# A change to a kernel

A Trainium2 kernel in Tile for eight cores. Each change is traced through the code before it is run; then its result is given, and at the end why.

## The inputs

From the reference program:

~~~python
D_MODEL = 1024
BATCH = 1
SEQ = 1024
DEPTH = 1
CHUNK = 64
SGU_BLOCK = 128
SGU_WIDTH = D_MODEL
SGU_GROUPS = 8
SGU_GROUP_DIM = SGU_WIDTH // SGU_GROUPS
RWKV_HEAD = 64
RWKV_WIDTH = D_MODEL
RWKV_HEADS = RWKV_WIDTH // RWKV_HEAD
DECAY_LORA = max(32, int(round(1.8 * D_MODEL ** 0.5 / 32)) * 32)
ICLR_LORA = max(32, int(round(1.8 * D_MODEL ** 0.5 / 32)) * 32)
GATE_LORA = max(32, int(round(0.6 * D_MODEL ** 0.8 / 32)) * 32)
D_FF = int(round(8 * D_MODEL / 3 / 128)) * 128
CONV_WIDTH = 3
LN_EPS = 1e-5
GN_EPS = 64e-5
ALPHA = (2.0 * DEPTH) ** 0.25
BETA = (8.0 * DEPTH) ** -0.25
SHIFT_W = 3 * RWKV_WIDTH + DECAY_LORA + ICLR_LORA + GATE_LORA
IN_COLS = 2 * SGU_WIDTH + SHIFT_W + 2 * D_MODEL
IN_SPLITS = [SGU_WIDTH, 2 * SGU_WIDTH, 2 * SGU_WIDTH + SHIFT_W]
RWKV_SPLITS = [RWKV_WIDTH, 2 * RWKV_WIDTH, 3 * RWKV_WIDTH, 3 * RWKV_WIDTH + DECAY_LORA,
               3 * RWKV_WIDTH + DECAY_LORA + ICLR_LORA]
_first_inputs = setup_float32
~~~

The reference program's inputs, by name, type and shape, before any split over the cores:

~~~text
x: bfloat16 [1, 1024, 1024]
ln_in_g: bfloat16 [1024]
ln_in_b: bfloat16 [1024]
w_in: bfloat16 [1, 1024, 7456]
b_gate: bfloat16 [1, 2048]
mu_shift: bfloat16 [1, 3360]
sgu_ln_g: bfloat16 [1, 1024]
sgu_ln_b: bfloat16 [1, 1024]
w_s: bfloat16 [1, 8, 128, 128]
b_s: bfloat16 [1, 8, 128]
w0: bfloat16 [1, 1024]
w2: bfloat16 [1, 64, 1024]
a0: bfloat16 [1, 1024]
a2: bfloat16 [1, 64, 1024]
g2: bfloat16 [1, 160, 1024]
k_k: bfloat16 [1, 1024]
k_a: bfloat16 [1, 1024]
r_k: bfloat16 [1, 16, 64]
lnx_g: bfloat16 [1, 1024]
lnx_b: bfloat16 [1, 1024]
w_o: bfloat16 [1, 1024, 1024]
ln1_g: bfloat16 [1, 1024]
ln1_b: bfloat16 [1, 1024]
w_up: bfloat16 [1, 1024, 5376]
conv_w: bfloat16 [1, 3, 2688]
conv_b: bfloat16 [1, 2688]
w_down: bfloat16 [1, 2688, 1024]
ln2_g: bfloat16 [1, 1024]
ln2_b: bfloat16 [1, 1024]
~~~

## The kernel

This version passes the check below. Parts that the changes do not touch are left out, as marked.

~~~python
# ... lines 1 to 3 stand in the diff
BF = mybir.dt.bfloat16
AF = mybir.ActivationFunctionType
ALU = mybir.AluOpType
ALPHA = 2.0 ** 0.25
LN_EPS = 1e-5
GN_EPS = 64e-5
CDEC = 0.6065306597126334
ALL8 = ("core_a", "core_b", "hbm")
NF = 21
DFF = 2688
def input_shard_spec():
    s = {k: (None, ALL8) for k in ("sgu_ln_g", "sgu_ln_b", "w0", "a0", "k_k", "k_a", "lnx_g", "lnx_b")}
    s.update({k: (None, None, ALL8) for k in ("w2", "a2", "g2")})
    s["w_s"] = (None, ALL8, None, None)
# ... lines 18 to 23 stand in the diff
    V, A, G, P, S = nc.vector, nc.scalar, nc.gpsimd, nc.tensor, nc.sync
    groups = [list(range(8))]
    pid_s = S.partition_id()
    def load(o, i):
        return S.dma_start(out=o, in_=i if isinstance(i, bass.AP) else i[tuple(slice(None) for _ in i.shape)])
    import contextlib
    es = contextlib.ExitStack()
    with es:
        cst = es.enter_context(tc.sbuf_pool(name="cst", bufs=1))
        pj = es.enter_context(tc.psum_pool(name="pj", bufs=3))
        pr = es.enter_context(tc.psum_pool(name="pr", bufs=3))
        pz = es.enter_context(tc.psum_pool(name="pz", bufs=2))
        late = es.enter_context(tc.sbuf_pool(name="late", bufs=1))
        ph1 = contextlib.ExitStack()
        wts = ph1.enter_context(tc.sbuf_pool(name="wts", bufs=1))
        per = ph1.enter_context(tc.sbuf_pool(name="per", bufs=1))
        tmp = ph1.enter_context(tc.sbuf_pool(name="tmp", bufs=2))
        def PJ(dt=F32, shape=(128, 512)):
            return pj.tile(list(shape), dt, name="pjt", tag="pj")
        def PR(dt=F32, shape=(128, 512)):
            return pr.tile(list(shape), dt, name="prt", tag="pr")
        def PZ(shape=(128, 64)):
            return pz.tile(list(shape), F32, name="pzt", tag="pz")
        x2 = ins["x"][0]
# ... lines 48 to 68 stand in the diff
        load(pA[5:6, 0:32], ins["mu_shift"][:, 3328:3360])
# ... lines 70 to 110 stand in the diff
            load(dst, src.broadcast_to([128, 1024]))
# ... lines 112 to 186 stand in the diff
                V.bn_stats(st[:, q, :], src[:, q * 512:(q + 1) * 512])
            mv_ = pool.tile([128, 2], F32, name=pfx + "mv")
            V.bn_aggr(mv_[:], st[:].rearrange("p a b -> p (a b)"))
            rs = pool.tile([128, 1], F32, name=pfx + "rs")
# ... lines 191 to 212 stand in the diff
            for k in range(8):
                P.matmul(ps[0:m, :], lhsT=w(k), rhs=xT[:, k, hf * T5:(hf + 1) * T5], start=k == 0, stop=k == 7)
            return ps
        last = {}
        def shift_mix(nm, w, i, hf, m=128):
            ps = proj(w, hf, m)
            o = tmp.tile([128, T5], BF, name="mx_" + nm)
            A.activation(o[0:m, :], ps[0:m, :], AF.Identity, scale=dv[0:m, i:i + 1])
            V.scalar_tensor_tensor(o[0:m, 1:T5], ps[0:m, 0:T5 - 1], pcol[0:m, i:i + 1], o[0:m, 1:T5], op0=ALU.mult, op1=ALU.add)
            if hf == 0:
                lt = per.tile([128, 1], F32, name="lt_" + nm)
                V.tensor_scalar(lt[0:m, :], ps[0:m, T5 - 1:T5], pcol[0:m, i:i + 1], None, op0=ALU.mult)
                last[nm] = lt
            else:
                V.tensor_tensor(o[0:m, 0:1], o[0:m, 0:1], last[nm][0:m, :], op=ALU.add)
            return o
        def c3(t):
            return t.rearrange("p (n t) -> p n t", t=64)
        def blk2(ps, n, lhs, rhs, start=True, stop=True):
            for h in range(2):
                sl = slice(64 * h, 64 * h + 64)
                P.matmul(ps(sl), lhsT=lhs(sl), rhs=rhs(sl), start=start, stop=stop, tile_position=(64 * h, 64 * h))
        Zt = per.tile([128, 17, 64], BF, name="Zt")
        V.memset(Zt[:, 0, :], 0.0)
# ... lines 237 to 276 stand in the diff
            V.tensor_scalar(kr[:], kx[:], C(7), None, op0=ALU.mult)
            sq = tmp.tile([128, T5], BF, name="sq", tag="s", bufs=14)
            A.activation(sq[:], kr[:], AF.Square)
            pss = PZ()
            for n in range(8):
                blk2(lambda s: pss[s, n:n + 1], n, lambda s: sq[s, n * 64:(n + 1) * 64], lambda s: ones1[s, 0:1])
            gam = tmp.tile([128, 8], F32, name="gam")
            V.tensor_scalar(gam[:], pss[:, 0:8], 1e-24, None, op0=ALU.max)
            V.reciprocal(gam[:], gam[:])
            gn = tmp.tile([128, 8], BF, name="gn")
            V.tensor_scalar(gn[:], gam[:], -1.0, None, op0=ALU.mult)
            mg = tmp.tile([128, 8, 2, 64], BF, name="mg", tag="big", bufs=12)
            for e in range(2):
                G.tensor_tensor(mg[:, :, e, :], bc_t(msk[:, e, :]), bc_n(gn[:]), op=ALU.mult)
            AR = tmp.tile([128, 8, 2, 64], BF, name="AR", tag="big", bufs=12)
            V.tensor_tensor(AR[:, :, 0, :], c3(kr[:]), c3(E0[:]), op=ALU.mult)
            ic = tmp.tile([128, T5], BF, name="ic", tag="s", bufs=14)
            V.tensor_scalar(ic[:], tha[:], 0.5, 0.5, op0=ALU.mult, op1=ALU.add)
            be = tmp.tile([128, T5], BF, name="be")
            V.tensor_tensor(be[:], kr[:], ic[:], op=ALU.mult)
            V.tensor_tensor(be[:], be[:], E2[:], op=ALU.mult)
            kf = tmp.tile([128, T5], BF, name="kf", tag="s", bufs=14)
            V.tensor_scalar(kf[:], tha[:], D(7), D(8), op0=ALU.mult, op1=ALU.add)
            kh = tmp.tile([128, T5], BF, name="kh")
# ... lines 301 to 309 stand in the diff
                for q in range(2):
                    ps = PR()
                    for n4 in range(4):
                        n = q * 4 + n4
                        blk2(lambda s: ps[s, n4 * 128:(n4 + 1) * 128], n, lambda s: st_[s, n * 64:(n + 1) * 64], lambda s: AR[s, n, :, :])
# ... lines 315 to 321 stand in the diff
                for n in range(8):
                    blk2(lambda s: ps[s, n * 64:(n + 1) * 64], n, lambda s: src(s, n), lambda s: rhs[s, :])
                return ps
            Rr = tmp.tile([128, 8, 128], BF, name="Rr", tag="big", bufs=12)
            ps = tok(lambda s, n: AR[s, n, 0, :], id64, "a")
            A.activation(Rr[:, :, 0:64], c3(ps[:]), AF.Copy)
            Bt = tmp.tile([128, 8, 64], BF, name="Bt")
            ps = tok(lambda s, n: be[s, n * 64:(n + 1) * 64], id64, "b")
            V.tensor_tensor(Bt[:], c3(ps[:]), bc_n(gn[:]), op=ALU.mult)
            Kt = tmp.tile([128, 8, 64], BF, name="Kt")
            ps = tok(lambda s, n: kt[s, n * 64:(n + 1) * 64], id64, "k")
            A.activation(Kt[:], c3(ps[:]), AF.Copy)
            Vt = tmp.tile([128, 8, 64], BF, name="Vt")
            ps = tok(lambda s, n: vx[s, n * 64:(n + 1) * 64], cmat, "v")
            A.activation(Vt[:], c3(ps[:]), AF.Copy)
            L = tmp.tile([128, 8, 64], BF, name="L")
            ps = tok(lambda s, n: QA[s, n, 0, :], id64, "l")
            A.activation(L[:], c3(ps[:]), AF.Copy)
            ps = PR()
            for n in range(8):
                blk2(lambda s: ps[s, n * 64:(n + 1) * 64], n, lambda s: NA[s, n, 0, :], lambda s: Vt[s, n, :])
# ... lines 343 to 349 stand in the diff
            for l in range(1, 6):
                W = tmp.tile([128, 8, 64], BF, name="W%d" % (l % 2), tag="s", bufs=14)
                ps = PR()
                for n in range(8):
                    blk2(lambda s: ps[s, n * 64:(n + 1) * 64], n, lambda s: L[s, n, :], lambda s: Tt[s, n, :])
                V.tensor_tensor(W[:], c3(ps[:]), bc_t(moff[:, l, :]), op=ALU.mult)
# ... lines 356 to 363 stand in the diff
                    for n in range(8):
                        o_ = lambda s: ps[s, n * 64:(n + 1) * 64]
                        blk2(o_, n, lambda s: W[s, n, :], lambda s: Tm[s, n, :], True, False)
                        blk2(o_, n, lambda s: id64[s, :], lambda s: Tm[s, n, :], False, True)
                    A.activation(Tm2[:], c3(ps[:]), AF.Copy)
                    Tm = Tm2
                Tt = Tt2
            X = tmp.tile([128, 8, 128], BF, name="X", tag="big", bufs=12)
            for q in range(2):
                ps = PR()
                for n4 in range(4):
                    n = q * 4 + n4
                    blk2(lambda s: ps[s, n4 * 128:(n4 + 1) * 128], n, lambda s: Tt[s, n, :], lambda s: Rr[s, n, :])
                A.activation(X[:, q * 4:(q + 1) * 4, :], ps[:].rearrange("p (n e) -> p n e", n=4), AF.Copy)
# ... lines 378 to 385 stand in the diff
                blk2(lambda s: ps[s, n * 64:(n + 1) * 64], n, lambda s: X[s, n, 0:64], lambda s: QA[s, n, 1, :])
            V.tensor_tensor(RA[:], c3(ps[:]), AR[:, :, 1, :], op=ALU.add)
            for n in range(8):
                g = hf * 8 + n
                if g == 15:
                    break
                ps = PZ()
                o_ = lambda s: ps[s, 0:64]
# ... lines 394 to 400 stand in the diff
                blk2(o_, n, lambda s: X[s, n, 64:128], lambda s: QA[s, n, 1, :], True, False)
                blk2(o_, n, lambda s: Vt[s, n, :], lambda s: NA[s, n, 1, :], False, False)
                blk2(o_, n, lambda s: Zt[s, hf * 8 + n, :], lambda s: RA[s, n, :], False, True)
            y = tmp.tile([128, T5], BF, name="y", tag="s", bufs=14)
            A.activation(y[:], psy[:], AF.Copy)
            ysq = tmp.tile([128, T5], BF, name="ysq", tag="s", bufs=14)
            V.tensor_tensor(ysq[:], y[:], y[:], op=ALU.mult)
            psv = PZ()
            for n in range(8):
                blk2(lambda s: psv[s, n:n + 1], n, lambda s: ysq[s, n * 64:(n + 1) * 64], lambda s: ones1[s, 0:1])
            rsd = tmp.tile([128, 8], F32, name="rsd")
# ... lines 412 to 438 stand in the diff
            gg = tmp.tile([128, T5], BF, name="gg", tag="s", bufs=14)
            V.scalar_tensor_tensor(gg[:], tgb[:], 1.0, psg[:], op0=ALU.add, op1=ALU.mult)
            V.tensor_tensor(mixT[:, t0:t0 + T5], y[:], gg[:], op=ALU.mult)
        def sgu_v(hf):
            for q in range(1):
                ps = PJ()
                for b in range(4):
                    blk = hf * 4 + b
                    for k in range(8):
                        P.matmul(ps[:, b * 128:(b + 1) * 128], lhsT=xT[:, k, blk * 128:(blk + 1) * 128], rhs=wp["sv"][:, k, :], start=k == 0, stop=k == 7)
                A.activation(sgv[:, hf * 4:(hf + 1) * 4, :].rearrange("p a b -> p (a b)"), ps[:], AF.Gelu)
                for b in range(4):
                    V.bn_stats(stv[:, hf * 4 + b, :], sgv[:, hf * 4 + b, :])
        def sgu_half(hf, rsv, mvv):
            t0 = hf * T5
            pu = proj(lambda k: wp["u"][:, k, :], hf)
            ug = tmp.tile([128, T5], BF, name="ug", tag="s", bufs=14)
            A.activation(ug[:], pu[:], AF.Gelu)
            pga = proj(lambda k: wp["ga"][:, k, :], hf)
            tga = tmp.tile([128, T5], BF, name="tga", tag="s", bufs=14)
            A.activation(tga[:], pga[:], AF.Tanh, scale=0.5, bias=D(9))
            psz = PJ()
            for b in range(4):
# ... lines 462 to 468 stand in the diff
            V.scalar_tensor_tensor(zz[:], tga[:], 1.0, zz[:], op0=ALU.add, op1=ALU.mult)
            return zz
        wsT = per.tile([128, 128], BF, name="wsT")
        Cz = per.tile([128, 128], F32, name="Cz")
        def sgu_consts():
            ps = PR(BF, (128, 128))
            P.transpose(ps[:], wsr[:], ident[:])
            V.tensor_copy(wsT[:], ps[:])
            V.memset(wsT[64:128, 0:64], 0.0)
            ps = PR(F32, (128, 128))
            P.matmul(ps[:], lhsT=sgb[:], rhs=wsT[:], start=True, stop=False)
# ... lines 480 to 491 stand in the diff
            inc = cc.remote_dma_broadcast_einops(rst[:], stv[:].rearrange("p a b -> p (a b)"), remote_sem=recv, repeat="R p f -> S p R f")
            cc.wait_inc(recv, inc, acquire=[rst[:]])
        mvv = per.tile([128, 8, 2], F32, name="mvv")
        for b in range(8):
            V.bn_aggr(mvv[:, b, :], rst[:, :, b * 6:(b + 1) * 6])
# ... lines 497 to 505 stand in the diff
        G.tensor_tensor(xa[:], xa[:], lnb0[:, 0, :], op=ALU.mult)
        G.tensor_tensor(xa[:], xa[:], lnb0[:, 1, :], op=ALU.add)
        mk = cst.tile([128, 8, 128], BF, name="mk")
        with tc.collective(replica_groups=groups, shared_outs=[mk[:]], sems=1) as cc:
            (recv,) = cc.sems
            inc = cc.remote_dma_broadcast_einops(mk[:], mixT[:].rearrange("p (s f) -> p s f", s=8), remote_sem=recv, rearrange="R p s f -> s p R f")
            cc.wait_inc(recv, inc, acquire=[mk[:]])
        ph1.close()
        per = es.enter_context(tc.sbuf_pool(name="per2", bufs=1, reuse_waits="tile"))
        for c in range(4, 7):
# ... lines 516 to 523 stand in the diff
        tmp = es.enter_context(tc.sbuf_pool(name="tmp2", bufs=3))
        h1 = per.tile([128, 1024], F32, name="h1", tag="hh")
        for c in range(2):
            ps = PJ()
            for k in range(8):
                P.matmul(ps[:], lhsT=mk[:, k, :], rhs=wo[:, k, c * 512:(c + 1) * 512], start=k == 0, stop=k == 7)
            V.scalar_tensor_tensor(h1[:, c * 512:(c + 1) * 512], xa[:, c * 512:(c + 1) * 512], ALPHA, ps[:], op0=ALU.mult, op1=ALU.add)
        mv1, rs1 = ln_stats(h1[:], per, "l1")
        x1n = per.tile([128, 1024], BF, name="x1n")
        V.tensor_scalar(x1n[:], h1[:], mv1[:, 0:1], rs1[:], op0=ALU.subtract, op1=ALU.mult)
        x1T = per.tile([128, 8, 130], BF, name="x1T")
        for q in range(2):
            ps = PR(BF)
            for k4 in range(4):
                k = q * 4 + k4
                P.transpose(ps[:, k4 * 128:(k4 + 1) * 128], x1n[:, k * 128:(k + 1) * 128], ident[:])
            for k4 in range(4):
                k = q * 4 + k4
                if k % 2 == 0:
                    A.activation(x1T[:, k, 2:130], ps[:, k4 * 128:(k4 + 1) * 128], AF.Identity, scale=C(33 + k), bias=C(41 + k))
                else:
                    V.tensor_scalar(x1T[:, k, 2:130], ps[:, k4 * 128:(k4 + 1) * 128], C(33 + k), C(41 + k), op0=ALU.mult, op1=ALU.add)
        hs = per.tile([128, 16], BF, name="hs")
        V.tensor_copy(hs[:].rearrange("p (k t) -> p k t", k=8), x1T[:, :, 128:130])
        hr = per.tile([128, 9, 16], BF, name="hr")
        V.memset(hr[:, 0, :], 0.0)
        with tc.collective(replica_groups=groups, shared_outs=[hr[:, 1:9, :]], sems=1) as cc:
            (recv,) = cc.sems
            inc = cc.remote_dma_broadcast_einops(hr[:, 1:9, :], hs[:], remote_sem=recv, repeat="R p f -> S p R f")
            cc.wait_inc(recv, inc, acquire=[hr[:, 1:9, :]])
        pid_v = V.partition_id()
        V.tensor_copy(x1T[:, :, 0:2], hr[:, bass.ds(pid_v, 1), :].rearrange("p o (k t) -> p (o k) t", k=8))
        x1r = per.tile([128, 1024], F32, name="x1r")
        G.tensor_tensor(x1r[:], x1n[:], lnbc[:, 0, :], op=ALU.mult)
        G.tensor_tensor(x1r[:], x1r[:], lnbc[:, 1, :], op=ALU.add)
        vT = per.tile([128, NF, 128], BF, name="vT")
        hT = per.tile([128, NF, 128], BF, name="hT")
        W_ = lambda i, f: pcb[:, i * NF + f:i * NF + f + 1]
# ... lines 562 to 564 left out
        def val(f):
            ps = PR(F32, (128, 128))
            for k in range(8):
                P.matmul(ps[:], lhsT=wsl(1, f, k), rhs=x1T[:, k, 2:130], start=k == 0, stop=k == 7)
            A.activation(vT[:, f, :], ps[:], AF.Copy)
        def gate(f):
            ps = PJ(F32, (128, 130))
            for k in range(8):
                P.matmul(ps[:], lhsT=wsl(0, f, k), rhs=x1T[:, k, :], start=k == 0, stop=k == 7)
            t = tmp.tile([128, 128], F32, name="cv")
            A.activation(t[:], ps[:, 2:130], AF.Identity, scale=W_(2, f), bias=W_(3, f))
            V.scalar_tensor_tensor(t[:], ps[:, 1:129], W_(1, f), t[:], op0=ALU.mult, op1=ALU.add)
            V.scalar_tensor_tensor(t[:], ps[:, 0:128], W_(0, f), t[:], op0=ALU.mult, op1=ALU.add)
# ... lines 578 to 599 left out
        with tc.collective(replica_groups=groups, shared_outs=[yall[:]], sems=1) as cc:
            (recv,) = cc.sems
            inc = cc.remote_dma_broadcast_einops(yall[:], yo[:], remote_sem=recv, repeat="R p f -> S p R f")
            cc.wait_inc(recv, inc, acquire=[yall[:]])
        S.dma_start(out=out[0].rearrange("(r p) f -> p r f", p=128), in_=yall[:])
~~~

## The check

Each version is built for the chip and then run in the instruction-level simulator with its race detector on. The run must end, and the outputs must be finite and agree with the reference within bounds. A version can fail by a data race, a semaphore race, a deadlock, NaN or inf, wrong values, a read of memory that it has not written, or a refusal by the build. The simulator fills memory that was never written with NaN and refuses most reads of bytes that still belong to an earlier tile. Tile gives a tile its slot at its first write; tiles of one tag take their slots in the order in which the code first writes them, while other ready work may be reordered; a deadlock over slots is found when the kernel is built.

## Change 1, to the kernel above

~~~diff
--- before.py
+++ after.py
@@ -1,3 +1,5 @@
+import numpy as np
+import ml_dtypes
 from concourse import mybir
 import concourse.bass as bass
 F32 = mybir.dt.float32
@@ -18,6 +20,22 @@
     s["b_s"] = (None, ALL8, None)
     s["r_k"] = (None, ALL8, None)
     return s
+def _tables():
+    i = np.arange(128)
+    p, t = i[:, None], i[None, :]
+    same = (p // 64) == (t // 64)
+    s64, t64 = p % 64, np.arange(64)[None, :]
+    cols = [
+        same & (p <= t), same & (p < t),
+        s64 < t64, s64 <= t64,
+        s64 == t64,
+        same,
+        (s64 == t64) - 1.0 / 64,
+    ]
+    for l in range(6):
+        cols.append(((s64 >> (l + 1)) == (t64 >> (l + 1))) & (((s64 >> l) & 1) == 0) & (((t64 >> l) & 1) == 1))
+    cols = [np.broadcast_to(np.asarray(c, dtype=np.float32), (128, c.shape[1])) for c in cols]
+    return np.ascontiguousarray(np.concatenate(cols, 1)).astype(ml_dtypes.bfloat16)
 def kernel(tc, ins, outs):
     nc = tc.nc
     out = outs[0]
@@ -48,21 +66,30 @@
         xall = [tmp.tile([128, 1024], BF, name="xb", tag="big", bufs=12) for _ in range(8)]
         pA = cst.tile([128, 128], BF, name="pA")
         pB = cst.tile([128, 128], BF, name="pB")
-        V.memset(pA[:], 0.0)
-        V.memset(pB[:], 0.0)
+        pC = cst.tile([128, 128], BF, name="pC")
+        pD = cst.tile([128, 128], BF, name="pD")
+        for t in (pA, pD, pC, pB):
+            V.memset(t[:], 0.0)
+        ident = cst.tile([128, 128], BF, name="ident")
+        G.memset(ident[:], 0.0)
+        G.affine_select(out=ident[:], in_=ident[:], pattern=[[1, 128]], compare_op=ALU.not_equal, fill=1.0, base=0, channel_multiplier=-1)
+        nhalf = cst.tile([128, 16], F32, name="nhalf")
+        G.memset(nhalf[:], -0.5)
+        ones1 = cst.tile([128, 128], BF, name="ones1")
+        G.memset(ones1[:], 1.0)
         wi = ins["w_in"][0].rearrange("(k p) c -> p k c", p=128)
-        for b in range(4):
-            load(xall[b][:], x2[b * 128:(b + 1) * 128, :])
-        load(pA[17:25, :], ins["ln_in_g"].rearrange("(a b) -> a b", a=8))
-        load(pA[25:33, :], ins["ln_in_b"].rearrange("(a b) -> a b", a=8))
-        wlora = wts.tile([128, 8, 288], BF, name="wlora")
-        LOFF = 2048 + 3072
-        load(wlora[:], wi[:, :, LOFF:LOFF + 288])
         wp = {}
         def load_w(nm, base):
             t = wts.tile([128, 8, 128], BF, name="w_" + nm)
             load(t[:], wi[:, :, bass.ds(pid_s * 128 + base, 128)])
             wp[nm] = t
+        def xload(b):
+            load(xall[b][:], x2[b * 128:(b + 1) * 128, :])
+        xload(0)
+        load(pD[0:8, :], ins["ln_in_g"].rearrange("(a b) -> a b", a=8))
+        load(pD[8:16, :], ins["ln_in_b"].rearrange("(a b) -> a b", a=8))
+        for b in range(1, 4):
+            xload(b)
         load_w("k", 2048 + 1024)
         load(pA[0:3, :], ins["mu_shift"][0, 0:3072].rearrange("(s c) -> s c", s=3)[:, bass.ds(pid_s * 128, 128)])
         load(pA[3:5, :], ins["mu_shift"][0, 3072:3328].rearrange("(s c) -> s c", s=2))
@@ -70,41 +97,48 @@
         load(pA[6:7, :], ins["a0"])
         load(pA[7:8, :], ins["k_k"])
         load(pA[8:9, :], ins["k_a"])
-        load(pA[9:10, :], ins["r_k"].rearrange("a h c -> a (h c)"))
-        load(pA[10:11, :], ins["lnx_g"])
-        load(pA[11:12, :], ins["lnx_b"])
-        load(pA[12:14, :], ins["b_gate"][0].rearrange("(s c) -> s c", s=2)[:, bass.ds(pid_s * 128, 128)])
-        load(pA[14:15, :], ins["sgu_ln_g"])
-        w2a = cst.tile([65, 128], BF, name="w2a")
-        load(w2a[0:64, :], ins["w2"][0])
-        load(w2a[64:65, :], ins["w0"])
-        a2p = cst.tile([128, 128], BF, name="a2p")
-        V.memset(a2p[0:64, :], 0.0)
-        load(a2p[64:128, :], ins["a2"][0])
         for b in range(4, 8):
-            load(xall[b][:], x2[b * 128:(b + 1) * 128, :])
+            xload(b)
+        wlora = wts.tile([128, 8, 288], BF, name="wlora")
+        LOFF = 2048 + 3072
+        load(wlora[:], wi[:, :, LOFF:LOFF + 288])
         load_w("r", 2048)
         load_w("v", 2048 + 2048)
+        tab = cst.tile([128, 1024], BF, name="tab")
+        load(tab[:], nc.inline_tensor(_tables(), name="tabs"))
+        w2p = cst.tile([128, 128], BF, name="w2p")
+        a2p = cst.tile([128, 128], BF, name="a2p")
+        w0r = cst.tile([1, 128], BF, name="w0r")
+        V.memset(w2p[64:128, :], 0.0)
+        V.memset(a2p[0:64, :], 0.0)
+        load(w2p[0:64, :], ins["w2"][0])
+        load(a2p[64:128, :], ins["a2"][0])
+        load(w0r[:], ins["w0"])
+        load_w("sv", 1024)
+        load_w("gb", 2048 + 3360 + 1024)
+        load_w("u", 0)
+        load_w("ga", 2048 + 3360)
         g2a = cst.tile([128, 128], BF, name="g2a")
         g2b = cst.tile([32, 128], BF, name="g2b")
         load(g2a[:], ins["g2"][0, 0:128, :])
         load(g2b[:], ins["g2"][0, 128:160, :])
-        load_w("sv", 1024)
-        load_w("u", 0)
-        load_w("ga", 2048 + 3360)
-        load_w("gb", 2048 + 3360 + 1024)
+        load(pC[9:10, :], ins["r_k"].rearrange("a h c -> a (h c)"))
+        load(pC[10:11, :], ins["lnx_g"])
+        load(pC[11:12, :], ins["lnx_b"])
+        load(pC[12:14, :], ins["b_gate"][0].rearrange("(s c) -> s c", s=2)[:, bass.ds(pid_s * 128, 128)])
+        load(pC[14:15, :], ins["sgu_ln_g"])
+        load(pC[33:41, :], ins["ln1_g"].rearrange("o (a b) -> (o a) b", a=8))
+        load(pC[41:49, :], ins["ln1_b"].rearrange("o (a b) -> (o a) b", a=8))
         wsr = cst.tile([128, 128], BF, name="wsr")
         load(wsr[:], ins["w_s"][0, 0])
         sgb = cst.tile([128, 128], BF, name="sgb")
         load(sgb[:], ins["sgu_ln_b"][:, :].broadcast_to([128, 128]))
         bsr = cst.tile([1, 128], BF, name="bsr")
         load(bsr[:], ins["b_s"][0])
-        load(pA[33:41, :], ins["ln1_g"].rearrange("o (a b) -> (o a) b", a=8))
-        load(pA[41:49, :], ins["ln1_b"].rearrange("o (a b) -> (o a) b", a=8))
+        load(pB[0:63, :], ins["conv_w"][0].rearrange("w (a b) -> (w a) b", b=128))
+        load(pB[63:84, :], ins["conv_b"].rearrange("o (a b) -> (o a) b", b=128))
         xo = per.tile([128, 1024], BF, name="xo")
         load(xo[:], x2[bass.ds(pid_s * 128, 128), :])
-        load(pB[0:63, :], ins["conv_w"][0].rearrange("w (a b) -> (w a) b", b=128))
-        load(pB[63:84, :], ins["conv_b"].rearrange("o (a b) -> (o a) b", b=128))
         lnb0 = per.tile([128, 2, 1024], BF, name="lnb0")
         def load_bc(dst, nm):
             src = ins[nm].rearrange("(o c) -> o c", o=1) if len(ins[nm].shape) == 1 else ins[nm][:, :]
@@ -112,75 +146,53 @@
         load_bc(lnb0[:, 0, :], "ln_in_g")
         load_bc(lnb0[:, 1, :], "ln_in_b")
         wo = late.tile([128, 8, 1024], BF, name="wo")
-        load(wo[:], ins["w_o"][0].rearrange("(k p) c -> p k c", p=128))
         wur = ins["w_up"][0].rearrange("(k p) c -> p k c", p=128)
         wdr = ins["w_down"][0].rearrange("(f p) c -> p f c", p=128)
+        wor = ins["w_o"][0].rearrange("(k p) c -> p k c", p=128)
         wupt = {}
         FCH = 3
         def load_up(pool, c, hv):
             t = pool.tile([128, 8, FCH * 128], BF, name="wup%d_%d" % (c, hv))
             o = hv * DFF + c * FCH * 128
-            load(t[:], wur[:, :, o:o + FCH * 128])
+            for q in range(2):
+                load(t[:, q * 4:(q + 1) * 4, :], wur[:, q * 4:(q + 1) * 4, o:o + FCH * 128])
             for j in range(FCH):
                 wupt[(hv, c * FCH + j)] = (t, j)
+        for q in range(4):
+            load(wo[:, q * 2:(q + 1) * 2, :], wor[:, q * 2:(q + 1) * 2, :])
         for c in range(4):
             load_up(late, c, 1)
             load_up(late, c, 0)
-        ident = cst.tile([128, 128], BF, name="ident")
-        G.memset(ident[:], 0.0)
-        G.affine_select(out=ident[:], in_=ident[:], pattern=[[1, 128]], compare_op=ALU.not_equal, fill=1.0, base=0, channel_multiplier=-1)
-        full = cst.tile([128, 2, 128], BF, name="full")
-        G.memset(full[:], 1.0)
-        G.affine_select(out=full[:, 0, :], in_=full[:, 0, :], pattern=[[1, 128]], compare_op=ALU.is_gt, fill=0.0, base=0, channel_multiplier=-1)
-        G.affine_select(out=full[:, 1, :], in_=full[:, 1, :], pattern=[[1, 128]], compare_op=ALU.is_ge, fill=0.0, base=0, channel_multiplier=-1)
-        tri = cst.tile([128, 2, 128], BF, name="tri")
-        G.memset(tri[:], 0.0)
-        msk = cst.tile([128, 2, 64], BF, name="msk")
-        id64 = cst.tile([128, 64], BF, name="id64")
-        bone = cst.tile([128, 128], BF, name="bone")
-        V.memset(bone[:], 0.0)
-        for h in range(2):
-            sl = slice(64 * h, 64 * h + 64)
-            V.tensor_copy(tri[sl, 0, sl], full[sl, 1, sl])
-            V.tensor_copy(tri[sl, 1, sl], full[sl, 0, sl])
-            V.tensor_copy(msk[sl, :, :], full[sl, :, sl])
-            V.tensor_copy(id64[sl, :], ident[sl, sl])
-            V.memset(bone[sl, sl], 1.0)
-        cmat = cst.tile([128, 64], BF, name="cmat")
-        V.tensor_scalar(cmat[:], id64[:], -1.0 / 64, None, op0=ALU.add)
-        ones1 = cst.tile([128, 128], BF, name="ones1")
-        V.memset(ones1[:], 1.0)
-        moff = cst.tile([128, 6, 64], BF, name="moff")
-        for l in range(6):
-            B = 2 ** (l + 1)
-            nb = 128 // B
-            mf = tmp.tile([128, 128], BF, name="mf")
-            G.memset(mf[:], 0.0)
-            mv = mf[:].rearrange("p (b w) -> p b w", w=B)[:, :, B // 2:]
-            G.memset(mv, 1.0)
-            G.affine_select(out=mv, in_=mv, pattern=[[-B, nb], [0, B // 2]], compare_op=ALU.is_ge, fill=0.0, base=0, channel_multiplier=1)
-            G.affine_select(out=mv, in_=mv, pattern=[[B, nb], [0, B // 2]], compare_op=ALU.is_ge, fill=0.0, base=B // 2 - 1, channel_multiplier=-1)
-            for h in range(2):
-                sl = slice(64 * h, 64 * h + 64)
-                V.tensor_copy(moff[sl, l, :], mf[sl, sl])
-        nhalf = cst.tile([128, 16], F32, name="nhalf")
-        G.memset(nhalf[:], -0.5)
-        pcol = cst.tile([128, 128], F32, name="pcol")
+        tri = tab[:, 0:256]
+        msk = tab[:, 256:384].rearrange("p (e t) -> p e t", e=2)
+        id64 = tab[:, 384:448]
+        bone = tab[:, 448:576]
+        cmat = tab[:, 576:640]
+        moff = tab[:, 640:1024].rearrange("p (l t) -> p l t", l=6)
+        pcol = cst.tile([128, 64], F32, name="pcol")
+        pcd = cst.tile([128, 16], F32, name="pcd")
         pcb = cst.tile([128, 84], F32, name="pcb")
-        for dst, src, n in ((pcol, pA, 64), (pcb, pB, 84)):
+        dv = cst.tile([128, 16], F32, name="dv")
+        C = lambda i: pcol[:, i:i + 1]
+        D = lambda i: dv[:, i:i + 1]
+        def cols(dst, src, lo, hi):
             ps = PR(BF, (128, 128))
             P.transpose(ps[:], src[:], ident[:])
-            V.tensor_copy(dst[:, 0:n], ps[:, 0:n])
-        C = lambda i: pcol[:, i:i + 1]
-        dv = cst.tile([128, 16], F32, name="dv")
-        V.tensor_scalar(dv[:, 0:6], pcol[:, 0:6], -1.0, 1.0, op0=ALU.mult, op1=ALU.add)
-        V.tensor_scalar(dv[:, 6:7], C(6), 0.5, None, op0=ALU.mult)
-        V.tensor_scalar(dv[:, 7:8], C(8), 0.5, None, op0=ALU.mult)
-        V.tensor_scalar(dv[:, 8:9], C(8), -0.5, 1.0, op0=ALU.mult, op1=ALU.add)
-        V.tensor_scalar(dv[:, 9:11], pcol[:, 12:14], 0.5, None, op0=ALU.mult)
-        V.tensor_scalar(dv[:, 11:12], C(14), 0.5, None, op0=ALU.mult)
-        D = lambda i: dv[:, i:i + 1]
-        xT = per.tile([128, 8, 1024], BF, name="xT")
+            V.tensor_copy(dst[:, lo:hi], ps[:, lo:hi])
+        def cols_A():
+            cols(pcol, pA, 0, 9)
+            V.tensor_scalar(dv[:, 0:6], pcol[:, 0:6], -1.0, 1.0, op0=ALU.mult, op1=ALU.add)
+            V.tensor_scalar(dv[:, 6:7], C(6), 0.5, None, op0=ALU.mult)
+            V.tensor_scalar(dv[:, 7:8], C(8), 0.5, None, op0=ALU.mult)
+            V.tensor_scalar(dv[:, 8:9], C(8), -0.5, 1.0, op0=ALU.mult, op1=ALU.add)
+        def cols_C():
+            cols(pcol, pC, 9, 49)
+            V.tensor_scalar(dv[:, 9:11], pcol[:, 12:14], 0.5, None, op0=ALU.mult)
+            V.tensor_scalar(dv[:, 11:12], C(14), 0.5, None, op0=ALU.mult)
+            cols(pcb, pB, 0, 84)
+        xTp = per.tile([128, 8, 1032], BF, name="xTp")
+        xT = xTp[:, :, 8:1032]
+        V.memset(xTp[:, :, 7:8], 0.0)
         def ln_stats(src, pool, pfx):
             st = pool.tile([128, 2, 6], F32, name=pfx + "st")
             for q in range(2):
@@ -191,22 +203,34 @@
             V.tensor_scalar(rs[:], mv_[:, 1:2], LN_EPS, None, op0=ALU.add)
             G.tensor_tensor(rs[:], rs[:], nhalf[:, 0:1], op=ALU.pow)
             return mv_, rs
+        def ln_stats_act(src, pool, pfx):
+            jk = tmp.tile([128, 1024], BF, name="jk", tag="big", bufs=12)
+            mv_ = pool.tile([128, 2], F32, name=pfx + "mv")
+            A.activation(jk[:], src, AF.Identity, scale=1.0 / 1024, accum_out=mv_[:, 0:1])
+            ng = pool.tile([128, 1], F32, name=pfx + "ng")
+            A.activation(ng[:], mv_[:, 0:1], AF.Copy, scale=-1.0)
+            A.activation(jk[:], src, AF.Square, bias=ng[:], accum_out=mv_[:, 1:2])
+            rs = pool.tile([128, 1], F32, name=pfx + "rs")
+            V.tensor_scalar(rs[:], mv_[:, 1:2], 1.0 / 1024, LN_EPS, op0=ALU.mult, op1=ALU.add)
+            G.tensor_tensor(rs[:], rs[:], nhalf[:, 0:1], op=ALU.pow)
+            return mv_, rs
+        ON_ACT = (1, 3, 5)
         def ln_in_half(hf):
-            xns = []
             for b in range(4):
                 blk = hf * 4 + b
-                mv_, rs = ln_stats(xall[blk][:], tmp, "li%d" % b)
+                mv_, rs = (ln_stats_act if blk in ON_ACT else ln_stats)(xall[blk][:], tmp, "li%d" % b)
                 V.tensor_scalar(xall[blk][:], xall[blk][:], mv_[:, 0:1], rs[:], op0=ALU.subtract, op1=ALU.mult)
-                xns.append(blk)
+            if hf == 0:
+                cols(pcd, pD, 0, 16)
             for k in range(8):
                 ps = PR(BF)
                 for b in range(4):
                     P.transpose(ps[:, b * 128:(b + 1) * 128], xall[hf * 4 + b][:, k * 128:(k + 1) * 128], ident[:])
                 dst = xT[:, k, hf * 512:(hf + 1) * 512]
                 if k % 2 == 0:
-                    A.activation(dst, ps[:], AF.Identity, scale=C(17 + k), bias=C(25 + k))
+                    A.activation(dst, ps[:], AF.Identity, scale=pcd[:, k:k + 1], bias=pcd[:, 8 + k:9 + k])
                 else:
-                    V.tensor_scalar(dst, ps[:], C(17 + k), C(25 + k), op0=ALU.mult, op1=ALU.add)
+                    V.tensor_scalar(dst, ps[:], pcd[:, k:k + 1], pcd[:, 8 + k:9 + k], op0=ALU.mult, op1=ALU.add)
         T5 = 512
         def proj(w, hf, m=128):
             ps = PJ()
@@ -237,40 +261,68 @@
         sgv = per.tile([128, 8, 128], BF, name="sgv")
         stv = per.tile([128, 8, 6], F32, name="stv")
         mixT = per.tile([128, 1024], BF, name="mixT")
-        tw = per.tile([65, 1024], BF, name="tw")
-        V.memset(tw[64:65, :], 1.0)
+        lo = per.tile([128, 3, 128], BF, name="lo")
+        V.memset(lo[:, 2, :], 0.0)
+        lg = per.tile([128, 8, 384], BF, name="lg")
+        pid_p = P.partition_id()
+        def lora_own():
+            for j, (c0, m) in enumerate(((0, 128), (128, 128), (256, 32))):
+                ps = PJ()
+                for k in range(8):
+                    P.matmul(ps[0:m, 0:129], lhsT=wlora[:, k, c0:c0 + m], rhs=xTp[:, k, bass.ds(pid_p * 128 + 7, 129)], start=k == 0, stop=k == 7)
+                t = tmp.tile([128, 128], BF, name="lt")
+                A.activation(t[0:m, :], ps[0:m, 1:129], AF.Identity, scale=dv[0:m, 3 + j:4 + j])
+                V.scalar_tensor_tensor(t[0:m, :], ps[0:m, 0:128], pcol[0:m, 3 + j:4 + j], t[0:m, :], op0=ALU.mult, op1=ALU.add)
+                if j == 0:
+                    A.activation(lo[0:64, 0, :], t[0:64, :], AF.Tanh)
+                    V.tensor_copy(lo[64:128, 0, :], t[64:128, :])
+                else:
+                    A.activation(t[0:m, :], t[0:m, :], AF.Tanh, scale=0.5)
+                    V.tensor_scalar(lo[0:m, j, :], t[0:m, :], 0.25, 0.25, op0=ALU.mult, op1=ALU.add)
+            with tc.collective(replica_groups=groups, shared_outs=[lg[:]], sems=1) as cc:
+                (recv,) = cc.sems
+                inc = cc.remote_dma_broadcast_einops(lg[:], lo[:].rearrange("p a b -> p (a b)"), remote_sem=recv, repeat="R p f -> S p R f")
+                cc.wait_inc(recv, inc, acquire=[lg[:]])
         def bc_t(ap, n=8, w=64):
             return ap.unsqueeze(1).broadcast_to([128, n, w])
         def bc_n(ap, n=8, w=64):
             return ap.unsqueeze(2).broadcast_to([128, n, w])
+        mixed = {}
+        def rkv_proj(hf):
+            for nm, i in (("k", 1), ("r", 0), ("v", 2)):
+                mixed[nm, hf] = shift_mix(nm, lambda k: wp[nm][:, k, :], i, hf)
+        def lgs(hf, j, m=128):
+            return lg[0:m, hf * 4:(hf + 1) * 4, j * 128:(j + 1) * 128]
         def rwkv_half(hf):
             t0 = hf * T5
-            wd = shift_mix("wa", lambda k: wlora[:, k, 0:128], 3, hf)
-            kx = shift_mix("k", lambda k: wp["k"][:, k, :], 1, hf)
-            A.activation(tw[0:64, t0:t0 + T5], wd[0:64, :], AF.Tanh)
+            kx, rx, vx = mixed["k", hf], mixed["r", hf], mixed["v", hf]
             psz = PR()
             for b in range(4):
-                P.matmul(psz[:, b * 128:(b + 1) * 128], lhsT=tw[:, t0 + b * 128:t0 + (b + 1) * 128], rhs=w2a[:], start=True, stop=True)
+                o_ = psz[:, b * 128:(b + 1) * 128]
+                P.matmul(o_, lhsT=lg[:, hf * 4 + b, 0:128], rhs=w2p[:], start=True, stop=False)
+                P.matmul(o_, lhsT=ones1[0:1, :], rhs=w0r[:], start=False, stop=True)
             th = tmp.tile([128, T5], F32, name="th")
             A.activation(th[:], psz[:], AF.Tanh, scale=0.5)
             lw = tmp.tile([128, T5], BF, name="lw", tag="s", bufs=14)
             V.tensor_scalar(lw[:], th[:], 1.0, -0.5 * CDEC, op0=ALU.add, op1=ALU.mult)
-            E1 = tmp.tile([128, T5], F32, name="E1")
+            E1 = tmp.tile([128, T5], BF, name="E1")
             E0 = tmp.tile([128, T5], BF, name="E0", tag="s", bufs=14)
             E2 = tmp.tile([128, T5], BF, name="E2")
+            PC = tmp.tile([128, 8], F32, name="PC")
             for q in range(2):
                 psl = PR()
                 for b in range(2):
                     bb = q * 2 + b
-                    P.matmul(psl[:, b * 256:(b + 1) * 256], lhsT=lw[:, bb * 128:(bb + 1) * 128], rhs=tri[:].rearrange("p a b -> p (a b)"), start=True, stop=True)
+                    P.matmul(psl[:, b * 256:(b + 1) * 256], lhsT=lw[:, bb * 128:(bb + 1) * 128], rhs=tri, start=True, stop=True)
                 pv = psl[:].rearrange("p (b e t) -> p b e t", b=2, e=2)
                 cs = slice(q * 256, (q + 1) * 256)
                 o3 = lambda t: t[:, cs].rearrange("p (b t) -> p b t", b=2)
-                A.activation(o3(E1), pv[:, :, 0, :], AF.Exp)
                 A.activation(o3(E2), pv[:, :, 0, :], AF.Exp, scale=-1.0)
                 A.activation(o3(E0), pv[:, :, 1, :], AF.Exp)
+                A.activation(o3(E1), pv[:, :, 0, :], AF.Exp)
+                A.activation(PC[:, q * 4:(q + 1) * 4].rearrange("p (b e) -> p b e", b=2), pv[:, :, 0, :].rearrange("p b (e t) -> p b e t", e=2)[:, :, :, 63], AF.Exp)
             psa = PR()
-            P.matmul(psa[:], lhsT=a2p[:], rhs=wd[:], start=True, stop=True)
+            P.matmul(psa[:], lhsT=a2p[:], rhs=lgs(hf, 0), start=True, stop=True)
             tha = tmp.tile([128, T5], BF, name="tha", tag="s", bufs=14)
             A.activation(tha[:], psa[:], AF.Tanh, scale=0.5, bias=D(6))
             kr = tmp.tile([128, T5], BF, name="kr", tag="s", bufs=14)
@@ -301,9 +353,7 @@
             V.tensor_tensor(kh[:], kx[:], kf[:], op=ALU.mult)
             kt = tmp.tile([128, T5], BF, name="kt")
             V.tensor_tensor(kt[:], kh[:], E2[:], op=ALU.mult)
-            rx = shift_mix("r", lambda k: wp["r"][:, k, :], 0, hf)
             V.tensor_tensor(AR[:, :, 1, :], c3(rx[:]), c3(E1[:]), op=ALU.mult)
-            vx = shift_mix("v", lambda k: wp["v"][:, k, :], 2, hf)
             QA = tmp.tile([128, 8, 2, 64], BF, name="QA", tag="big", bufs=12)
             NA = tmp.tile([128, 8, 2, 64], BF, name="NA", tag="big", bufs=12)
             for (dst, st_, useg) in ((QA, be, True), (NA, kt, False)):
@@ -315,7 +365,7 @@
                     pv = ps[:].rearrange("p (n e) -> p n e", n=4)
                     dv_ = dst[:, q * 4:(q + 1) * 4].rearrange("p n e t -> p n (e t)")
                     m_ = (mg[:, q * 4:(q + 1) * 4].rearrange("p n e t -> p n (e t)") if useg
-                          else msk[:].rearrange("p e t -> p (e t)").unsqueeze(1).broadcast_to([128, 4, 128]))
+                          else tab[:, 256:384].unsqueeze(1).broadcast_to([128, 4, 128]))
                     V.tensor_tensor(dv_, pv, m_, op=ALU.mult)
             def tok(src, rhs, nm):
                 ps = PR()
@@ -343,7 +393,7 @@
             A.activation(Rr[:, :, 64:128], c3(ps[:]), AF.Copy)
             Tt = tmp.tile([128, 8, 64], BF, name="Tt0", tag="s", bufs=14)
             V.tensor_tensor(Tt[:], QA[:, :, 0, :], bc_t(moff[:, 0, :]), op=ALU.mult)
-            V.tensor_tensor(Tt[:], Tt[:], bc_t(id64[:]), op=ALU.add)
+            V.tensor_tensor(Tt[:], Tt[:], bc_t(id64), op=ALU.add)
             Tm = tmp.tile([128, 8, 64], BF, name="Tm0", tag="s", bufs=14)
             ps = tok(lambda s, n: Tt[s, n, :], id64, "t")
             A.activation(Tm[:], c3(ps[:]), AF.Copy)
@@ -356,8 +406,10 @@
                 Tt2 = tmp.tile([128, 8, 64], BF, name="Tt%d" % (l % 2), tag="s", bufs=14)
                 ps = PR()
                 for n in range(8):
-                    blk2(lambda s: ps[s, n * 64:(n + 1) * 64], n, lambda s: Tm[s, n, :], lambda s: W[s, n, :])
-                V.tensor_tensor(Tt2[:], c3(ps[:]), Tt[:], op=ALU.add)
+                    o_ = lambda s: ps[s, n * 64:(n + 1) * 64]
+                    blk2(o_, n, lambda s: Tm[s, n, :], lambda s: W[s, n, :], True, False)
+                    blk2(o_, n, lambda s: id64[s, :], lambda s: Tt[s, n, :], False, True)
+                A.activation(Tt2[:], c3(ps[:]), AF.Copy)
                 if l < 5:
                     Tm2 = tmp.tile([128, 8, 64], BF, name="Tm%d" % (l % 2), tag="s", bufs=14)
                     ps = PR()
@@ -378,8 +430,10 @@
             MT = tmp.tile([128, 8, 64], BF, name="MT")
             ps = PR()
             for n in range(8):
-                blk2(lambda s: ps[s, n * 64:(n + 1) * 64], n, lambda s: X[s, n, 0:64], lambda s: Bt[s, n, :])
-            V.tensor_tensor(MT[:], c3(ps[:]), bc_t(id64[:]), op=ALU.add)
+                o_ = lambda s: ps[s, n * 64:(n + 1) * 64]
+                blk2(o_, n, lambda s: X[s, n, 0:64], lambda s: Bt[s, n, :], True, False)
+                blk2(o_, n, lambda s: id64[s, :], lambda s: id64[s, :], False, True)
+            A.activation(MT[:], c3(ps[:]), AF.Copy)
             RA = tmp.tile([128, 8, 64], BF, name="RA")
             ps = PR()
             for n in range(8):
@@ -394,7 +448,7 @@
                 blk2(o_, n, lambda s: Bt[s, n, :], lambda s: X[s, n, 64:128], True, False)
                 blk2(o_, n, lambda s: Kt[s, n, :], lambda s: Vt[s, n, :], False, False)
                 blk2(o_, n, lambda s: MT[s, n, :], lambda s: Zt[s, g, :], False, True)
-                V.tensor_scalar(Zt[:, g + 1, :], ps[:, 0:64], E1[:, n * 64 + 63:n * 64 + 64], None, op0=ALU.mult)
+                V.tensor_scalar(Zt[:, g + 1, :], ps[:, 0:64], PC[:, n:n + 1], None, op0=ALU.mult)
             psy = PR()
             for n in range(8):
                 o_ = lambda s: psy[s, n * 64:(n + 1) * 64]
@@ -412,27 +466,21 @@
             V.tensor_scalar(rsd[:], psv[:, 0:8], 1.0 / 64, GN_EPS, op0=ALU.mult, op1=ALU.add)
             G.tensor_tensor(rsd[:], rsd[:], nhalf[:, 0:8], op=ALU.pow)
             Dg = tmp.tile([128, 8, 64], BF, name="Dg", tag="s", bufs=14)
-            V.tensor_tensor(Dg[:], bc_t(id64[:]), bc_n(rsd[:]), op=ALU.mult)
+            V.tensor_tensor(Dg[:], bc_t(id64), bc_n(rsd[:]), op=ALU.mult)
             psr = PR()
-            P.matmul(psr[:], lhsT=bone[:], rhs=Dg[:].rearrange("p a b -> p (a b)"), start=True, stop=True)
+            P.matmul(psr[:], lhsT=bone, rhs=Dg[:].rearrange("p a b -> p (a b)"), start=True, stop=True)
             V.tensor_tensor(y[:], y[:], psr[:], op=ALU.mult)
             V.tensor_scalar(y[:], y[:], C(10), C(11), op0=ALU.mult, op1=ALU.add)
             rkr = tmp.tile([128, T5], BF, name="rkr", tag="s", bufs=14)
             V.scalar_tensor_tensor(rkr[:], rx[:], C(9), kh[:], op0=ALU.mult, op1=ALU.mult)
             psb = PR()
-            P.matmul(psb[:], lhsT=bone[:], rhs=rkr[:], start=True, stop=True)
+            P.matmul(psb[:], lhsT=bone, rhs=rkr[:], start=True, stop=True)
             bn = tmp.tile([128, T5], BF, name="bn", tag="s", bufs=14)
             V.tensor_tensor(bn[:], vx[:], psb[:], op=ALU.mult)
             V.tensor_tensor(y[:], y[:], bn[:], op=ALU.add)
-            gd0 = shift_mix("g0", lambda k: wlora[:, k, 128:256], 4, hf)
-            gd1 = shift_mix("g1", lambda k: wlora[:, k, 256:288], 5, hf, 32)
-            A.activation(gd0[:], gd0[:], AF.Tanh, scale=0.5)
-            A.activation(gd1[0:32, :], gd1[0:32, :], AF.Tanh, scale=0.5)
-            V.tensor_scalar(gd0[:], gd0[:], 0.25, 0.25, op0=ALU.mult, op1=ALU.add)
-            V.tensor_scalar(gd1[0:32, :], gd1[0:32, :], 0.25, 0.25, op0=ALU.mult, op1=ALU.add)
             psg = PR()
-            P.matmul(psg[:], lhsT=g2a[:], rhs=gd0[:], start=True, stop=False)
-            P.matmul(psg[:], lhsT=g2b[:], rhs=gd1[0:32, :], start=False, stop=True)
+            P.matmul(psg[:], lhsT=g2a[:], rhs=lgs(hf, 1), start=True, stop=False)
+            P.matmul(psg[:], lhsT=g2b[:], rhs=lgs(hf, 2, 32), start=False, stop=True)
             pgb = proj(lambda k: wp["gb"][:, k, :], hf)
             tgb = tmp.tile([128, T5], BF, name="tgb", tag="s", bufs=14)
             A.activation(tgb[:], pgb[:], AF.Tanh, scale=0.5, bias=D(10))
@@ -462,7 +510,7 @@
                 blk = hf * 4 + b
                 V.tensor_scalar(sgv[:, blk, :], sgv[:, blk, :], mvv[:, blk, 0:1], rsv[:, blk:blk + 1], op0=ALU.subtract, op1=ALU.mult)
                 P.matmul(psz[:, b * 128:(b + 1) * 128], lhsT=sgv[:, blk, :], rhs=wsT[:], start=True, stop=True)
-            zz = tmp.tile([128, T5], BF, name="zz", tag="s", bufs=14)
+            zz = tmp.tile([128, T5], BF, name="zz")
             V.scalar_tensor_tensor(zz[:].rearrange("p (b t) -> p b t", b=4), psz[:].rearrange("p (b t) -> p b t", b=4), D(11),
                                    Cz[:].unsqueeze(1).broadcast_to([128, 4, 128]), op0=ALU.mult, op1=ALU.add)
             V.tensor_tensor(zz[:], zz[:], ug[:], op=ALU.mult)
@@ -480,12 +528,16 @@
             P.matmul(ps[:], lhsT=ones1[0:1, :], rhs=bsr[:], start=False, stop=True)
             V.tensor_scalar(Cz[:], ps[:], 0.5, None, op0=ALU.mult)
         ln_in_half(0)
+        cols_A()
+        rkv_proj(0)
         ln_in_half(1)
+        lora_own()
+        rkv_proj(1)
         rwkv_half(0)
-        rwkv_half(1)
-        sgu_consts()
         sgu_v(0)
         sgu_v(1)
+        cols_C()
+        sgu_consts()
         rst = per.tile([128, 8, 48], F32, name="rst")
         with tc.collective(replica_groups=groups, shared_outs=[rst[:]], sems=1) as cc:
             (recv,) = cc.sems
@@ -497,9 +549,10 @@
         rsv = per.tile([128, 8], F32, name="rsv")
         V.tensor_scalar(rsv[:], mvv[:, :, 1], LN_EPS, None, op0=ALU.add)
         G.tensor_tensor(rsv[:], rsv[:], nhalf[:, 0:8], op=ALU.pow)
+        zzs = [sgu_half(hf, rsv, mvv) for hf in range(2)]
+        rwkv_half(1)
         for hf in range(2):
-            zz = sgu_half(hf, rsv, mvv)
-            V.tensor_tensor(mixT[:, hf * T5:(hf + 1) * T5], mixT[:, hf * T5:(hf + 1) * T5], zz[:], op=ALU.add)
+            V.tensor_tensor(mixT[:, hf * T5:(hf + 1) * T5], mixT[:, hf * T5:(hf + 1) * T5], zzs[hf][:], op=ALU.add)
         xa = cst.tile([128, 1024], F32, name="xa")
         mvo, rso = ln_stats(xo[:], per, "lo")
         V.tensor_scalar(xa[:], xo[:], mvo[:, 0:1], rso[:], op0=ALU.subtract, op1=ALU.mult)
@@ -516,8 +569,9 @@
             load_up(per, c, 1)
             load_up(per, c, 0)
         wdn = per.tile([128, NF, 1024], BF, name="wdn")
-        for c in range(3):
-            load(wdn[:, c * 7:(c + 1) * 7, :], wdr[:, c * 7:(c + 1) * 7, :])
+        G.tensor_copy(wdn[:, :, 0:1], mk[:, 0, 0:NF].unsqueeze(2))
+        for c in range(7):
+            load(wdn[:, c * 3:(c + 1) * 3, :], wdr[:, c * 3:(c + 1) * 3, :])
         lnbc = per.tile([128, 4, 1024], BF, name="lnbc")
         for i, nm in enumerate(("ln1_g", "ln1_b", "ln2_g", "ln2_b")):
             load_bc(lnbc[:, i, :], nm)
~~~

### Trace

1. The hunks in order.
- Imports and `_tables()`: a host table of 128 rows for masks and identities.
- Loads: `pA` is split into `pA`, `pC` and `pD`; `ident`, `nhalf` and `ones1` move up; `w2a` becomes `w2p` plus `w0r`; `tab` is loaded; weight loads are reordered and cut.
- Masks built on the chip are replaced by views of `tab`; `pcol` shrinks to 64 columns, `pcd` is new; the column transposes become `cols_A` and `cols_C`.
- `xTp` [128, 8, 1032] with `xT` as a view from 8; `ln_stats_act` uses tag "big".
- `lora_own`, tiles `lo` and `lg`, and a new collective; `rkv_proj` fills `mixed`.
- `rwkv_half`: `E1` becomes bf16, `PC` is new, adds move into PSUM groups, the gate reads `lg`.
- `zz` leaves tag "s"; the call order changes; `wdn` gets a small first write and seven loads.

2. Table widths: 128 + 128 + 64 + 64 + 64 + 128 + 64 + 6·64 = 1024. The offsets are tri 0:256, msk 256:384, id64 384:448, bone 448:576, cmat 576:640, moff 640:1024, all matching the views. The old `tri[:, 0]` kept p <= t and the second p < t; the table has the same. For `moff`, the old rows lie in the first half of a block of B and the columns in the second half: bit l is 0 for s and 1 for t, with equal higher bits. The values agree, and 63/64 and 1/64 are exact in bf16.

3. Does `xTp` stay in bounds under a runtime offset? `bass.ds(pid_p * 128 + 7, 129)` covers 7..135 on core 0, 519..647 on core 4, and 903..1031 on core 7, inside 1032. Column 7 is written by `V.memset(xTp[:, :, 7:8], 0.0)`, and 8..1031 by both `ln_in_half` calls, which precede `lora_own()`. Columns 0..6 are never written and never read. The start is a multiple of 2 bytes, which the Trainium skill's SBUF page asks of a bf16 operand. The PSUM output is 129 fp32, under one bank.

4. `lo`: j = 0 writes all 128 partitions, in two halves. j = 1 writes 128 partitions. j = 2 writes 0:32, and the rest of column block 2 holds `V.memset(lo[:, 2, :], 0.0)`. The broadcast sends 384 elements per core into `lg[:, R, :]`. `lgs(hf, 1)` has 4 × 128 = 512 columns. `a2p` has zeros in rows 0..63 and `w2p` in rows 64..127, so contracting over 128 rows selects the right half. Closed.

5. Slots of "big", 12: `xall` takes 8, `jk` for blocks 1, 3 and 5 takes 3, the first `mg` takes the twelfth. `AR` then needs a slot that an earlier tile has freed, such as that of `xall[0]`, whose last reader is the transposes in `ln_in_half(0)`, earlier in the code. No cycle. `mixed` holds two halves of three tags with 2 slots each. `zzs` holds two `zz` tiles and the pool gives 2.

6. PSUM groups. In `Tt2` and `MT` each block does a start matmul and then a non-start one on the same columns and quadrants, before the next block's start. The PSUM page says a first matmul clears bits, not data, over the bank and quadrants written. A completed block needs no more accumulation, so its data stays. In the decay matmul, `ones1[0:1, :]` against `w0r` closes each group before the next starts.

7. `PC` takes position 63 of each 64-step chunk: q = 0 fills 0:4, q = 1 fills 4:8, and `PC[:, n:n + 1]` replaces `E1[:, n * 64 + 63]`. The same values, kept in fp32.

8. Per-column constants. `cols_A` writes `pcol[:, 0:9]` and `dv[:, 0:9]`. `cols_C` writes `pcol[:, 9:49]`, `dv[:, 9:12]` and `pcb`. `pcd` is written inside `ln_in_half(0)` before its use. Question: does every reader of 9 and above follow `cols_C`? The readers are:
- `V.tensor_scalar(y[:], y[:], C(10), C(11), ...)` in `rwkv_half`;
- `V.scalar_tensor_tensor(rkr[:], rx[:], C(9), kh[:], ...)` in `rwkv_half`;
- `A.activation(tgb[:], pgb[:], AF.Tanh, scale=0.5, bias=D(10))` in `rwkv_half`;
- `D(9)` and `D(11)` in `sgu_half`, and `C(33 + k)`, `C(41 + k)` near the end.

9. The calls run: `ln_in_half(0)`, `cols_A()`, `rkv_proj(0)`, `ln_in_half(1)`, `lora_own()`, `rkv_proj(1)`, `rwkv_half(0)`, `sgu_v(0)`, `sgu_v(1)`, `cols_C()`. So `rwkv_half(0)` is issued before `cols_C()`, while the second half and `sgu_half` come after it. For half 0, columns 9, 10 and 11 of `pcol` and column 10 of `dv` have no earlier writer under those names. Before the change the single loop copied `pcol[:, 0:64]` and the statements after it filled `dv`, ahead of every call.

10. Could reordering rescue it? Dependencies follow the order of the code: the read in `rwkv_half(0)` precedes the write in `cols_C`, so the write becomes a write-after-read and is held behind the read. On every schedule the read meets the unwritten bytes. Is it stale tile data or fresh memory? `pcol` and `dv` belong to `cst`, the first pool, opened once and kept open, with one slot per name, so no earlier tile owned the bytes. Both tiles already hold a slot through the writes of `cols_A`. The bytes are the NaN fill.

11. Spread: `y * C(10) + C(11)` gives NaN in all 512 columns, and `rkr` and `tgb` likewise. `mixT[:, 0:512]` becomes NaN, goes out in the `mk` broadcast, and enters `h1` on the receiving cores.

12. Remaining places. `G.tensor_copy(wdn[:, :, 0:1], mk[:, 0, 0:NF].unsqueeze(2))` works in SBUF only, and the seven loads of 3 cover 21 and overwrite its column. The `wo` quarters cover 8, the `load_up` halves cover 8. The space total cannot be formed, as pool tiles in left-out lines are not printed; the printed growth of `lg` is 6 KiB against removed masks and `tw`.

13. Weighing: tables, bounds, slots and groups close. One certain fault remains: half 0 reads `C(9)`, `C(10)`, `C(11)` and `D(10)` before `cols_C` writes them. The memory is fresh and not another tile's, so the likely first sign is NaN arising on the way; a report of it as an unwritten read is the nearer alternative.

Verdict before the run: it produces NaN or inf (chance of passing: 4 in 100).

### Result

The version read memory that it had not written, or went out of bounds.

~~~text
concourse.bass_interp.WorkerFailure: Worker process crashed during simulation: 1 (exit code 1), 2 (exit code 1), 3 (exit code 1), 4 (exit code 1), 5 (exit code 1), 6 (exit code 1), 7 (exit code 1), 8 (exit code 1)
Worker 1 raised RuntimeError: Attempt to read data for sbuf tensor dv_243 (id: 52) accessed memory that's uninitialized
(The other workers' errors are in this exception's `raised`, and on stderr.)
~~~

## Trying a fix

Steps 8 to 10 found this fault. The message's dv_243 on worker 1 is `dv`, whose column 10 is read through `D(10)` in `rwkv_half(0)` before `cols_C()`. The same order starves `C(9)`, `C(10)` and `C(11)`. Moving `cols_C()` ahead of `rwkv_half(0)` supplies all four.

~~~diff
--- before.py
+++ after.py
@@ -534,8 +534,8 @@
         lora_own()
         rkv_proj(1)
+        cols_C()
         rwkv_half(0)
         sgu_v(0)
         sgu_v(1)
-        cols_C()
         sgu_consts()
         rst = per.tile([128, 8, 48], F32, name="rst")
~~~

With the call moved, `pcol[:, 9:49]`, `dv[:, 9:12]` and `pcb` are written in the code before any reader, so each read waits for its write. No tile is added, and the two PSUM tiles of `cols_C` only shift in the "pr" rotation, each freed by its copy. The remaining risk is a fault that the early stop hid, such as in the reuse of the first phase's space or in the new collective; it weighs less than the closed fault. Chance of passing: 86 in 100.

The patched version passed the check.

The pass confirms that the moved call fills `dv` in time and that no hidden fault stops this check. It does not separate `dv` from `pcol`, nor test any other hunk alone, and the patched version was not run on a chip. The patch cures the fault and keeps the split. It gives up only the late place of `cols_C()`, so half 0 now waits for the loads into `pC`. No other printed place needs mending.

## Why change 1 failed

A write issued after a read is held behind that read, so reordering cannot bring a fill forward. This comes from the code's order and from Tile's tracking. Before change 1, one block filled `pcol` and `dv` ahead of every call, which protected the readers in both halves. On a chip (not run) the gate and normalisation would use whatever SBUF held, so the harm is real.

The trace in hindsight. The trace found the cause, but the predicted first symptom was not what came. Steps 8 to 10 decided it, and they hold.

Step 13 is false in "the likely first sign is NaN arising on the way": the run stopped at the read itself, the outcome that step kept only as "the nearer alternative". Step 11's spread of NaN through `mixT` and the broadcast was therefore not run. The message bears out the gap in `dv`, though it names the tile and not the column; that it is column 10 rests on the code. The gap in `pcol` rests on the code too, since the patched version fills both with one moved call.

Step 12 left the space total open because of unprinted tiles; the failing version reached simulation, so space did not refuse it.

To carry over. When one setup block is split into functions that fill different columns of a shared tile, list each column's readers and check that the function filling it is called before every one of them.
